# A change to a kernel

A Trainium2 kernel in Tile. Each change is traced through the code before it is run; then its result is given, and at the end why.

## The inputs

From the reference program:

~~~python
D_MODEL = 1024
BATCH = 1
SEQ = 1024
DEPTH = 2
GRID_W = 64
CTX_LEN = 256
N_MIXERS = 4
MIX_CONV = 0
MIX_POOL = 1
MIX_MLA = 2
MIX_CHUNK = 3
BRANCH = D_MODEL
EPS = 1e-6
CONV_WIDTH = 31
POOL_WINDOWS = (2, 4, 8, 16)
POOL_GROUP = BRANCH // len(POOL_WINDOWS)
MLA_HEADS = D_MODEL // 128
MLA_NOPE = 128
MLA_ROPE = 64
MLA_V = 128
MLA_Q_RANK = 3 * D_MODEL // 8
MLA_KV_RANK = D_MODEL // 4
MLA_KVC = MLA_KV_RANK + MLA_ROPE
MLA_SCALE = (MLA_NOPE + MLA_ROPE) ** -0.5
ROPE_THETA = 10000.0
Q_BLOCK = 128
CHUNK = 128
CHUNK_GROUPS = 8
CHUNK_GC = BRANCH // CHUNK_GROUPS
kernel_name = 'hybrid_interleaved_diffusion_block'
_drawn_inputs = setup_inputs
def setup_inputs(seed: int = 0) -> dict:
    key = jax.random.key(seed)
    ks = iter(jax.random.split(key, 40))
    def nrm(shape, s):
        return jax.random.normal(next(ks), shape, jnp.float32) * s
    nA, nB, nC, nD = (_n_layers_of(k) for k in range(N_MIXERS))
    D, E = D_MODEL, BRANCH
    HQK = MLA_HEADS * (MLA_NOPE + MLA_ROPE)
    HKV = MLA_HEADS * (MLA_NOPE + MLA_V)
    HV = MLA_HEADS * MLA_V
    return {
        'x': nrm((BATCH, SEQ, D), 1.0),
        'c': nrm((BATCH, D), 1.0),
        'ctx': nrm((BATCH, CTX_LEN, D), 1.0),
        'c_ctx': nrm((D,), 1.0),
        'norm_g': 1.0 + nrm((DEPTH, D), 0.05),
        'w_mod': nrm((DEPTH, D, 3 * D), 0.5 * D ** -0.5),
        'b_mod': nrm((DEPTH, 3 * D), 0.01),
        'cv_w_in': nrm((nA, D, 3 * E), D ** -0.5),
        'cv_dw': nrm((nA, CONV_WIDTH, E), CONV_WIDTH ** -0.5),
        'cv_db': nrm((nA, E), 0.01),
        'cv_ln_g': 1.0 + nrm((nA, E), 0.05),
        'cv_ln_b': nrm((nA, E), 0.01),
        'cv_w_out': nrm((nA, E, D), E ** -0.5),
        'pl_w_in': nrm((nB, D, 2 * E), D ** -0.5),
        'pl_w_grp': nrm((nB, len(POOL_WINDOWS), POOL_GROUP, POOL_GROUP), POOL_GROUP ** -0.5),
        'pl_scale': 1.0 + nrm((nB, E), 0.05),
        'pl_w_out': nrm((nB, E, D), E ** -0.5),
        'ml_w_in': nrm((nC, D, MLA_KVC + MLA_Q_RANK + HV), D ** -0.5),
        'ml_q_norm': 1.0 + nrm((nC, MLA_Q_RANK), 0.05),
        'ml_kv_norm': 1.0 + nrm((nC, MLA_KV_RANK), 0.05),
        'ml_w_uq': nrm((nC, MLA_Q_RANK, HQK), MLA_Q_RANK ** -0.5),
        'ml_w_ukv': nrm((nC, MLA_KV_RANK, HKV), MLA_KV_RANK ** -0.5),
        'ml_nope_norm': 1.0 + nrm((nC, 2, MLA_NOPE), 0.05),
        'ml_rope_norm': 1.0 + nrm((nC, 2, MLA_ROPE), 0.05),
        'ml_w_out': nrm((nC, HV, D), HV ** -0.5),
        'ch_w_in': nrm((nD, D, 3 * E), D ** -0.5),
        'ch_ln_g': 1.0 + nrm((nD, E), 0.05),
        'ch_ln_b': nrm((nD, E), 0.01),
        'ch_w_s': nrm((nD, CHUNK_GROUPS, CHUNK, CHUNK), CHUNK ** -0.5),
        'ch_b_s': 1.0 + nrm((nD, CHUNK, CHUNK_GROUPS), 0.05),
        'ch_w_out': nrm((nD, E, D), E ** -0.5),
    }
def setup_inputs(seed=0):
    import zlib
    import numpy as np
    out = dict(_drawn_inputs(seed))
    spreads = {}
    factors = {'norm_g': 3.738,
     'b_mod': 6.801,
     'cv_db': 8.0,
     'cv_ln_g': 8.0,
     'cv_ln_b': 33.185,
     'pl_scale': 6.262}
    for name, (base, spread) in spreads.items():
        noise = np.random.default_rng([zlib.crc32(name.encode()), seed]).standard_normal(out[name].shape)
        drawn = base * np.exp(spread * noise) if base else spread * noise
        out[name] = jnp.asarray(drawn.astype(out[name].dtype))
    for name, factor in factors.items():
        out[name] = (out[name] * factor).astype(out[name].dtype)
    return out
~~~

## The kernel

This version passes the check below.

~~~python
from contextlib import ExitStack, contextmanager
from itertools import islice
import concourse.bass as bass
import concourse.tile as tile
from concourse import mybir
from concourse.masks import make_identity
from concourse._compat import with_exitstack
F32 = mybir.dt.float32
F32R = mybir.dt.float32r
AF = mybir.ActivationFunctionType
ALU = mybir.AluOpType
P = 128
D = 1024
L = 1024
KT = 8
HW = 512
TAPS = 31
MID = TAPS // 2
EPS = 1e-6
PAD = 8
FIRST = 4
POOL_CT = ((1, 3, 5), (1, 3, 5, 6, 7))
PAIRS = ((0, 2), (1, 3), (4, 6), (5, 7))
CORD = [ct for p in PAIRS for ct in p]
FILL = (4, 6, 5, 7)
EARLY = 12
MIX_AT = 4
ZORD = ((0, 1, 2, 3, 4, 6, 5, 7), (0, 1, 2, 3, 5, 6, 7, 4))
ZDVE = (2, 1)
HOLD = (4, 4, 4, 4)
GAPS = (2, 3, 1, 3)
LAST = 2
MID_OUT = 6
WE = (0, 1, 0, 1)
WP = 0
TAIL = 8
NA = HW - TAIL
NB = L - NA
V_C, V_G0, V_G1, V_DB, V_LG, V_LB, V_PS, V_BM, V_DW = 0, 1, 2, 3, 4, 5, 6, 7, 13
NV = V_DW + TAPS
AFTER = mybir.DependencyInfo(mybir.DependencyClass.NoSync, mybir.DependencyReason.DATA)
CONVS = [
    [(0, 0), (0, 1), (0, 2), (0, 3), (0, 4)],
    [(0, 5)],
    [(0, 6)],
    [(0, 7)],
    [(1, 0), (1, 1), (1, 2), (1, 3), (1, 4), (1, 5), (1, 6), (1, 7)],
]
@with_exitstack
def hybrid_kernel(ctx, tc, xT, vecs, wm, cv_first, cv_w, cv_wo, pl_w, pl_grp, pl_wo, out):
    nc = tc.nc
    const = ctx.enter_context(tc.tile_pool(name="const", bufs=1))
    S = ctx.enter_context(tc.tile_pool(name="sb", bufs=1))
    PS = ctx.enter_context(tc.tile_pool(name="ps", bufs=1, space=bass.MemoryType.PSUM))
    DR = ctx.enter_context(tc.tile_pool(name="dr", bufs=1, space=bass.MemoryType.DRAM))
    RINGS = {"w": 4, "raw": 4, "sg": 2, "sq": 2, "pr": 2, "vs": 1}
    WIDTH = {"E": 2 * NB, "Z": 2 * (NB + 2 * PAD), "sg": NB + 2 * PAD, "pr": NB}
    LATER = 1 << 20
    tc.cur_priority = 4 * LATER
    pending = []
    @contextmanager
    def priority(shift):
        base = tc.cur_priority
        tc.cur_priority = base + shift
        yield
        tc.cur_priority = base
    def step(n=1):
        for _ in range(n):
            if pending and next(pending[0], None) is None:
                pending.pop(0)
    def unit(tag, name, dt=F32, cols=1024):
        width = WIDTH.get(tag[0], 1024)
        return S.tile([P, width], dt, tag=tag, name=name, bufs=RINGS.get(tag, 1))[:, :cols]
    def half(tag, name, dt=F32, cols=HW):
        return S.tile([P, WIDTH.get(tag, HW)], dt, tag=tag, name=name, bufs=RINGS[tag])[:, :cols]
    def raw(name):
        return unit("raw", name)
    def bank(tag, name):
        return PS.tile([P, HW], F32, tag=tag, name=name, bufs={"mm": 5, "ax": 1, "cv": 2}[tag])
    def mmps(name):
        return bank("mm", name)
    def axps(name):
        return bank("ax", name)
    def hs(h):
        return slice(h * HW, (h + 1) * HW)
    def bl(j):
        return slice(j * P, (j + 1) * P)
    def packed(tags, name):
        res = []
        for j, tag in enumerate(tags):
            u = unit(tag, f"{name}{j}")
            res += [u[:, hs(0)], u[:, hs(1)]]
        return res
    def pair(region, i, name):
        return unit(f"{region}{i}", name + "h", F32R), unit(f"{region}{i + 1}", name + "l", F32R)
    VT = const.tile([P, KT, NV], F32, name="VT")
    nc.sync.dma_start(out=VT, in_=vecs)
    ident = const.tile([P, P], F32, name="ident")
    make_identity(nc, ident)
    ones = const.tile([P, P], F32, name="ones")
    nc.gpsimd.memset(ones, 1.0)
    onesd = const.tile([P, P], F32, name="onesd")
    nc.gpsimd.memset(onesd, 1.0 / D)
    mhalf = const.tile([P, 8], F32, name="mhalf")
    nc.gpsimd.memset(mhalf, -0.5)
    edge, ecol, n_edge = {}, const.tile([P, 32], F32, name="ecol"), 0
    for w in (2, 4, 8, 16):
        lo = n_edge
        for t in range(w // 2):
            nc.gpsimd.memset(ecol[:, n_edge : n_edge + 1], w / (t + w // 2))
            n_edge += 1
        mid = n_edge
        for t in range(L - w // 2 + 1, L):
            nc.gpsimd.memset(ecol[:, n_edge : n_edge + 1], w / (L - t + w // 2))
            n_edge += 1
        edge[w] = (lo, mid, n_edge)
    def vcol(ct, i):
        return VT[:, ct, i : i + 1]
    s_c = const.tile([P, KT], F32, name="s_c")
    nc.scalar.activation(s_c, VT[:, :, V_C], AF.Sigmoid)
    nc.vector.tensor_tensor(out=s_c, in0=s_c, in1=VT[:, :, V_C], op=ALU.mult)
    bsc = const.tile([P, 2, KT], F32, name="bsc")
    for i in range(2):
        nc.vector.tensor_scalar(bsc[:, i, :], VT[:, :, V_BM + 3 * i + 1], 1.0, None, ALU.add)
    def hi_part(hi, src, add=None):
        if add is None:
            return nc.scalar.copy(hi, src)
        return nc.scalar.activation(hi, src, AF.Identity, bias=add)
    def lo_part(hi, lo, src, add=None, eng=nc.vector):
        if add is None:
            return eng.tensor_tensor(out=lo, in0=src, in1=hi.bitcast(F32), op=ALU.subtract)
        return nc.vector.scalar_tensor_tensor(
            out=lo, in0=src, scalar=add, in1=hi.bitcast(F32), op0=ALU.add, op1=ALU.subtract
        )
    def split_to(hi, lo, src, add=None, eng=nc.vector):
        hi_part(hi, src, add)
        lo_part(hi, lo, src, add, eng)
        return hi, lo
    ordered = tc.keep_in_program_order
    @contextmanager
    def behind(instructions):
        with ExitStack() as stack:
            for i in instructions:
                stack.enter_context(tc.issue_after(i.ins))
            yield
    split_done = [None]
    def load_next(out, in_):
        ordered(nc.sync.dma_start(out=out, in_=in_))
    def load_split(src, name, slots=None, load=nc.sync.dma_start, eng=nc.vector):
        r = raw(name)
        load(out=r, in_=src)
        u = pair(*slots, name) if slots else (unit("w", name + "h", F32R), unit("w", name + "l", F32R))
        hi_part(u[0], r)
        split_done[0] = lo_part(*u, r, eng=eng)
        return u
    def mm3(ps, w, r, first, last):
        nc.tensor.matmul(ps, w[0], r[0], start=first, stop=False)
        nc.tensor.matmul(ps, w[0], r[1], start=False, stop=False)
        nc.tensor.matmul(ps, w[1], r[0], start=False, stop=last)
    def cut(pair, sl):
        return pair[0][:, sl], pair[1][:, sl]
    def gemm(ps, w, r, after=(), start=KT // 2):
        for kt in range(KT):
            with behind(after if kt >= start else ()):
                mm3(ps, cut(w, bl(kt)), r[kt], kt == 0, kt == KT - 1)
    def diagonals(dg, cols):
        return nc.vector.tensor_tensor(
            out=dg.rearrange("p (j q) -> p j q", j=4),
            in0=ident.unsqueeze(1).broadcast_to((P, 4, P)),
            in1=cols.unsqueeze(2).broadcast_to((P, 4, P)),
            op=ALU.mult,
        )
    spread_done = [None]
    def rstd_rows(total, name, fill=None):
        vp = axps(f"vp{name}")
        with priority(-LATER):
            for j in range(4):
                nc.tensor.matmul(vp[:, j : j + 1], total[:, bl(j)], ones[:, 0:1], start=True, stop=True)
        ve = S.tile([P, 4], F32, tag="ve", name=f"ve{name}", bufs=2)
        scaled = nc.vector.tensor_scalar(ve, vp[:, 0:4], 1.0 / D, EPS, ALU.mult, ALU.add)
        rs = S.tile([P, 4], F32, tag="vr", name=f"vr{name}", bufs=2)
        nc.gpsimd.tensor_tensor(out=rs, in0=ve, in1=mhalf[:, 0:4], op=ALU.pow)
        rb = axps(f"rb{name}")
        dg = half("sq", f"dg{name}")
        with priority(-LATER):
            spread = diagonals(dg, rs)
            done = nc.tensor.matmul(rb, ones, dg, start=True, stop=True)
        if fill is not None:
            fill(GAPS[2], scaled)
            fill(GAPS[3], spread)
        spread_done[0] = spread
        return rb, done
    def squares(xs, name, eng):
        total = half("vs", f"va{name}")
        def add(i):
            if i == 0:
                nc.scalar.activation(total, xs[i], AF.Square)
                return None
            sq = half("sq", f"sq{name}{i}")
            nc.scalar.activation(sq, xs[i], AF.Square)
            return eng.tensor_tensor(out=total, in0=total, in1=sq, op=ALU.add)
        return total, add
    def dot(w, out, eng):
        if eng is nc.vector:
            eng.scalar_tensor_tensor(
                out=w, in0=w, scalar=1.0, in1=s_row, op0=ALU.mult, op1=ALU.mult, accum_out=out
            )
        else:
            eng.tensor_tensor(out=w, in0=w, in1=s_row, op=ALU.mult)
            nc.scalar.activation(w, w, AF.Copy, accum_out=out)
    def gemv(layer, part, res, eng, after=()):
        for kt in range(KT):
            w = raw(f"wm{layer}{part}{kt}")
            nc.sync.dma_start(out=w, in_=wm[layer, part, kt])
            with behind(after):
                dot(w, res[:, kt : kt + 1], eng)
            if kt < KT - 1:
                yield True
        add = bsc[:, layer, :] if part == 1 else VT[:, :, V_BM + 3 * layer + part]
        nc.vector.tensor_tensor(out=res, in0=res, in1=add, op=ALU.add)
        if part == 1:
            nc.vector.tensor_tensor(out=res, in0=res, in1=VT[:, :, V_G0 + layer], op=ALU.mult)
    xs = [None, None]
    def load_x(h):
        xs[h] = packed([f"{'FZ'[h]}{j}" for j in range(4)], f"x{h}")
        for kt in range(KT):
            load_next(xs[h][kt], xT[bl(kt), hs(h)])
    def norm_x(h):
        total, add = squares(xs[h], f"x{h}", (nc.vector, nc.gpsimd)[h])
        for kt in range(KT):
            last = add(kt)
        return last, rstd_rows(total, f"x{h}")[0]
    a0 = const.tile([P, KT], F32, name="a0")
    sh0 = const.tile([P, KT], F32, name="sh0")
    s_row = const.tile([P, D], F32, name="s_row")
    for h in range(2):
        ps = mmps(f"ps_s{h}")
        dg = half("pr", f"dgs{h}")
        diagonals(dg, s_c[:, 4 * h : 4 * h + 4])
        nc.tensor.matmul(ps, ones, dg, start=True, stop=True)
        nc.scalar.copy(s_row[:, hs(h)], ps)
    def mod_block(kt):
        dots = []
        for part in range(2):
            w = unit("w" if part else "raw", f"wmb{kt}{part}")
            load_next(w, wm[0, part, kt])
            dots.append(S.tile([P, 1], F32, tag=f"dot{part}", name=f"dot{kt}{part}", bufs=2))
            dot(w, dots[part], (nc.gpsimd, nc.vector)[part])
        nc.vector.tensor_tensor(out=sh0[:, kt : kt + 1], in0=dots[0], in1=vcol(kt, V_BM), op=ALU.add)
        nc.vector.tensor_scalar(
            a0[:, kt : kt + 1], dots[1], bsc[:, 0, kt : kt + 1], vcol(kt, V_G0), ALU.add, ALU.mult
        )
    hT = [[None] * KT, [None] * KT]
    hTu, hi_done, h_done = {}, [], []
    def modulate(h, kt):
        x, a, sh = xs[h][kt], a0[:, kt : kt + 1], sh0[:, kt : kt + 1]
        if kt % 2 == 0:
            hTu[h] = pair("EF"[h], kt, f"h{h}{kt}")
        hT[h][kt] = cut(hTu[h], hs(kt % 2))
        if h == 0:
            with behind(h_done[-1:]):
                nc.vector.scalar_tensor_tensor(out=x, in0=x, scalar=a, in1=rbs[0], op0=ALU.mult, op1=ALU.mult)
            hi_done.append(hi_part(hT[h][kt][0], x, sh))
            h_done.append(lo_part(*hT[h][kt], x, sh))
        else:
            (nc.vector, nc.gpsimd)[kt % 2].tensor_tensor(out=x, in0=x, in1=rbs[1], op=ALU.mult)
            nc.scalar.activation(x, x, AF.Identity, scale=a, bias=sh)
            split_to(*hT[h][kt], x)
    ys = [None] * KT
    def gate_ab(ct, h, pa, pb):
        if ys[ct] is None:
            ys[ct] = unit(f"Y{ct}", f"y{ct}")
        sg = half("sg", f"sig{ct}{h}")
        return [
            nc.scalar.activation(sg, pb, AF.Sigmoid),
            nc.vector.tensor_tensor(out=ys[ct][:, hs(h)], in0=pa, in1=sg, op=ALU.mult),
        ]
    load_x(0)
    with priority(-LATER):
        x_done, rb = norm_x(0)
    rbs = [rb, None]
    rb_kept = half("pr", "rbs0")
    nc.scalar.copy(rb_kept[:, :HW], rb)
    w0 = []
    fronts = [(n, ct) for ct in range(FIRST) for n in (1, 0)][:-1]
    pf = {f: bank("cv" if i < 2 else "mm", f"pf{f[0]}{f[1]}") for i, f in enumerate(fronts)}
    def wfirst(kt, n, ct):
        return cut(w0[kt], slice((n * FIRST + ct) * P, (n * FIRST + ct + 1) * P))
    for kt in range(KT):
        with behind([x_done] + hi_done[:1] if kt == 1 else [x_done]):
            mod_block(kt)
            w0.append(
                load_split(
                    cv_first[kt],
                    f"w0{kt}",
                    ("Q", 2 * kt) if kt < 4 else ("Y", 2 * kt - 4) if kt < 7 else None,
                    load_next,
                )
            )
        modulate(0, kt)
        rbs[0] = rb_kept[:, :HW]
        if kt < KT - LAST:
            for (n, ct), ps in pf.items():
                mm3(ps, wfirst(kt, n, ct), hT[0][kt], kt == 0, False)
        if kt == 3:
            load_x(1)
        if kt == 5:
            _, rb = norm_x(1)
            rbs[1] = half("pr", "rbs1")
            nc.scalar.copy(rbs[1], rb)
    for ct in (1, 2, 0, 3):
        for n in (1, 0):
            if (n, ct) in pf:
                for kt in range(KT - LAST, KT):
                    mm3(pf[n, ct], wfirst(kt, n, ct), hT[0][kt], False, kt == KT - 1)
    for ct in (1, 2, 0):
        gated = gate_ab(ct, 0, pf[0, ct], pf[1, ct])
    for kt in range(KT):
        modulate(1, kt)
    gt0, sh1, a1, gt1 = (const.tile([P, KT], F32, name=n) for n in ("gt0", "sh1", "a1", "gt1"))
    early = [gemv(0, 2, gt0, nc.gpsimd), gemv(1, 0, sh1, nc.vector)]
    for i in range(KT):
        with behind(gated if i >= 3 else []):
            for job in early:
                next(job, None)
    pending.append(gemv(1, 1, a1, nc.vector))
    for h, ct in [(0, FIRST - 1)] + [(1, ct) for ct in range(FIRST)]:
        ps = [pf.get((n, ct)) if h == 0 else None for n in range(2)]
        for n in (1, 0):
            if ps[n] is None:
                ps[n] = mmps(f"pg{n}{ct}{h}")
                for kt in range(KT):
                    mm3(ps[n], wfirst(kt, n, ct), hT[h][kt], kt == 0, kt == KT - 1)
        gate_ab(ct, h, ps[0], ps[1])
    zs = [[None] * KT, [None] * KT]
    zu = {}
    def span(h, k):
        s = k - MID
        a, b = max(h * HW, -s), min((h + 1) * HW, L - s)
        return slice(a - h * HW, b - h * HW), slice(a + s, b + s)
    def conv(h, ct, taps=None, count=None):
        with priority(LATER * (1 + h)):
            for _ in islice(taps or conv_taps(h, ct), count):
                pass
    def conv_taps(h, ct):
        y = ys[ct]
        p = [ct in q for q in PAIRS].index(True)
        if (h, p) not in zu:
            zu[h, p] = unit(("Z0", "Z1", "Z2", "Z3", "Y8", "Y9", "Y0", "Y1")[4 * h + p], f"z{h}{p}")
        z = zs[h][ct] = zu[h, p][:, hs(PAIRS[p].index(ct))]
        def dw(k):
            return vcol(ct, V_DW + k)
        order = [MID, MID - 1] + [k for k in range(TAPS) if k not in (MID, MID - 1)]
        if ct in POOL_CT[h]:
            for k in order:
                o, i = span(h, k)
                if k == MID:
                    nc.scalar.activation(z, y[:, i], AF.Identity, scale=dw(k), bias=vcol(ct, V_DB))
                else:
                    pr = half("pr", f"pr{h}{ct}{k}")
                    nc.scalar.activation(pr[:, o], y[:, i], AF.Copy, scale=dw(k))
                    nc.gpsimd.tensor_tensor(out=z[:, o], in0=z[:, o], in1=pr[:, o], op=ALU.add)
                yield
            return
        acc = [bank("cv", f"cv{h}{ct}{j}") for j in range(2)]
        for n, k in enumerate(order):
            o, i = span(h, k)
            a = acc[n % 2]
            if n < 2:
                nc.vector.tensor_scalar(a[:, o], y[:, i], dw(k), None, ALU.mult)
                if o.start:
                    nc.vector.memset(a[:, : o.start], 0.0)
            else:
                nc.vector.scalar_tensor_tensor(
                    out=a[:, o], in0=y[:, i], scalar=dw(k), in1=a[:, o], op0=ALU.mult, op1=ALU.add
                )
            yield
        nc.scalar.activation(z, acc[0], AF.Identity, bias=vcol(ct, V_DB))
        nc.vector.tensor_tensor(out=z, in0=z, in1=acc[1], op=ALU.add)
    for ct in range(FIRST, KT):
        wb = load_split(cv_w[KT + ct], f"wb{ct}")
        step(2)
        wa = load_split(cv_w[ct], f"wa{ct}")
        step(2)
        ps = {}
        for h in range(2):
            for n, w in ((1, wb), (0, wa)):
                ps[n, h] = mmps(f"ps{n}{ct}{h}")
                gemm(ps[n, h], w, hT[h])
            gate_ab(ct, h, ps[0, h], ps[1, h])
        for job in CONVS[ct - FIRST]:
            conv(*job)
    sgd = [[DR.tile([P, 1024], F32, name=f"sgd{h}{j}") for j in range(4)] for h in range(2)]
    def gate_g(ct, halves, after=(), start=KT // 2):
        wg = load_split(cv_w[2 * KT + ct], f"wg{ct}{halves[0]}")
        for h in halves:
            ps = mmps(f"psg{ct}{h}")
            gemm(ps, wg, hT[h], after, start)
            s = half("sg", f"sgw{ct}{h}")
            nc.scalar.activation(s, ps, AF.Silu)
            i = CORD.index(ct)
            nc.sync.dma_start(out=sgd[h][i // 2][:, hs(i % 2)], in_=s)
    for ct in CORD[:6]:
        gate_g(ct, (0,) if ct in FILL else (0, 1))
    sums_done = [None, None]
    def layernorm(h, fill=None):
        z = [zs[h][ct] for ct in CORD]
        zsum = half("vs", f"zsum{h}")
        first, *others = [zs[h][ct] for ct in ZORD[h]]
        for i, v in enumerate(others):
            eng = nc.vector if i >= KT - 1 - ZDVE[h] else nc.gpsimd
            last = eng.tensor_tensor(out=zsum, in0=zsum if i else first, in1=v, op=ALU.add)
            if eng is nc.gpsimd:
                sums_done[h] = last
        mu = axps(f"mu{h}")
        with priority(-LATER):
            nc.tensor.matmul(mu, onesd, zsum, start=True, stop=True)
        if fill is not None:
            fill(GAPS[0], last)
        total = half("vs", f"va{h}")
        for i in range(KT):
            nc.vector.tensor_tensor(out=z[i], in0=z[i], in1=mu, op=ALU.subtract)
            if i == 0:
                nc.scalar.activation(total, z[i], AF.Square)
                continue
            sq = half("pr" if h and i % 2 else "sq", f"sqz{h}{i}")
            if h == 0 and i % 2:
                nc.vector.tensor_tensor(out=sq, in0=z[i], in1=z[i], op=ALU.mult)
            else:
                nc.scalar.activation(sq, z[i], AF.Square)
            added = nc.vector.tensor_tensor(out=total, in0=total, in1=sq[:, :HW], op=ALU.add)
        if fill is not None:
            fill(GAPS[1], added)
        return z, *rstd_rows(total, f"z{h}", fill)
    def gate_norm(h, z, rb):
        y1, gates = [], []
        for p in range(KT // 2):
            gates.append(unit(("Q6", "Q7", "Y2", "Y4")[2 * h + p % 2], f"sgr{h}{p}"))
            nc.sync.dma_start(out=gates[p], in_=sgd[h][p])
            u = pair("E", 2 * p, f"y1{h}{p}")
            y1 += [cut(u, hs(j)) for j in range(2)]
        for i in range(-2, KT):
            if i >= 0:
                ordered(nc.vector.tensor_tensor(out=z[i], in0=z[i], in1=gates[i // 2][:, hs(i % 2)], op=ALU.mult))
                ordered(nc.vector.tensor_copy(y1[i][0], z[i]))
                end = ordered(lo_part(*y1[i], z[i]))
            if i + 2 < KT:
                ct, v = CORD[i + 2], z[i + 2]
                mul = nc.vector.tensor_tensor(out=v, in0=v, in1=rb, op=ALU.mult)
                if i > -2:
                    ordered(mul)
                last = nc.scalar.activation(v, v, AF.Silu, scale=vcol(ct, V_LG), bias=vcol(ct, V_LB))
        return y1, [last, end]
    x1d = [DR.tile([P, L], F32, name=f"x1d{m}") for m in range(KT)]
    def out_half(h, y1, ws, done):
        group = len(ws)
        x1 = packed([f"Z{j}" for j in range(4)], f"xr{h}")
        for m in range(KT):
            nc.sync.dma_start(out=x1[m], in_=xT[bl(m), hs(h)])
        total, add = squares(x1, f"y{h}", nc.vector)
        def finish(m, ps):
            nc.vector.scalar_tensor_tensor(
                out=x1[m], in0=ps, scalar=gt0[:, m : m + 1], in1=x1[m], op0=ALU.mult, op1=ALU.add
            )
            nc.sync.dma_start(out=x1d[m][:, hs(h)], in_=x1[m])
            add(m)
        pss = [mmps(f"pso{h}{m}") for m in range(group)]
        for i, kt in enumerate(CORD):
            for m in range(group):
                mm3(pss[m], cut(ws[m], bl(kt)), y1[i], i == 0, i == KT - 1)
        for m in range(group):
            finish(m, pss[m])
        for m in range(group, KT):
            with behind(done if h == 0 and m < group + 2 else []):
                w = load_split(cv_wo[m], f"wo{h}{m}", eng=(nc.vector, nc.gpsimd)[h])
            ps = mmps(f"pso{h}{m}")
            for i, kt in enumerate(CORD):
                mm3(ps, cut(w, bl(kt)), y1[i], i == 0, i == KT - 1)
            finish(m, ps)
        return x1, total
    def h2_half(h, x1, total, region, first):
        rb, rb_done = rstd_rows(total, f"y{h}")
        res = []
        for kt in range(KT + 1):
            if kt < KT:
                if kt % 2 == 0:
                    u = pair(region, first + kt, f"h2{h}{kt}")
                x = x1[kt]
                mul = nc.vector.scalar_tensor_tensor(
                    out=x, in0=x, scalar=a1[:, kt : kt + 1], in1=rb, op0=ALU.mult, op1=ALU.mult
                )
                if kt:
                    ordered(mul)
                res.append(cut(u, hs(kt % 2)))
                hi_part(res[kt][0], x, sh1[:, kt : kt + 1])
            if kt:
                end = ordered(lo_part(*res[kt - 1], x1[kt - 1], sh1[:, kt - 1 : kt]))
        return res, end, rb_done
    ws = [load_split(cv_wo[m], f"wo0{m}", ("Q", 2 * m)) for m in range(3)]
    step(100)
    early_taps = conv_taps(1, 0)
    def fill(count, ins):
        with behind([ins]):
            conv(1, 0, early_taps, count)
    z, rb, rb_done = layernorm(0, fill)
    gate_g(CORD[6], (0,), [rb_done], HOLD[0])
    gate_g(CORD[7], (0,), [rb_done], 0)
    y1, done = gate_norm(0, z, rb)
    with behind(done[1:]):
        conv(1, 0, early_taps)
        for ct in (1, 3):
            conv(1, ct)
        taps = conv_taps(1, 2)
        conv(1, 2, taps, EARLY)
    x1, total = out_half(0, y1, ws, done)
    h2_0, h2_done, rb_done = h2_half(0, x1, total, "Q", 0)
    for ct in FILL:
        gate_g(ct, (1,), [rb_done] if ct == FILL[-1] else [], HOLD[1])
    vtail = const.tile([P, KT, 2 * PAD], F32, name="vtail")
    qtail = const.tile([P, KT, TAIL], F32, name="qtail")
    pieces = [[slice(0, NA)], [slice(0, NB // 2), slice(NB // 2, NB)]]
    count = [NA, NB]
    lo_at = [HW, NB]
    y2, first_q = [[], []], [None, None]
    def hi_lo(u, part):
        return u[:, : count[part]], u[:, lo_at[part] : lo_at[part] + count[part]]
    def window_mean(ct, part, v, s):
        w, n = 2 << (ct // 2), count[part]
        m = n + 2 * PAD - 1
        nc.vector.tensor_tensor(out=s[:, :m], in0=v[:, :m], in1=v[:, 1 : m + 1], op=ALU.add)
        step = 2
        while step < w:
            m -= step
            nc.vector.tensor_tensor(out=s[:, :m], in0=s[:, :m], in1=s[:, step : step + m], op=ALU.add)
            step *= 2
        lo, mid, hi = edge[w]
        b = PAD - w // 2
        if part == 0:
            e, f = slice(b, b + mid - lo), slice(lo, mid)
        else:
            e, f = slice(b + n - (hi - mid), b + n), slice(mid, hi)
        if f.stop > f.start:
            nc.gpsimd.tensor_tensor(out=s[:, e], in0=s[:, e], in1=ecol[:, f], op=ALU.mult)
        s = s[:, b : b + n]
        nc.vector.scalar_tensor_tensor(
            out=s, in0=s, scalar=1.0 / w, in1=v[:, PAD : PAD + n], op0=ALU.mult, op1=ALU.subtract
        )
        return split_to(*hi_lo(unit(f"Z{1 + ct % 2}", f"pd{ct}{part}", F32R, 2 * lo_at[part]), part), s)
    def layer1_group(g, part, h2, early=()):
        n = count[part]
        wide = n + 2 * PAD
        r = raw(f"gr{g}{part}")[:, :HW]
        nc.sync.dma_start(out=r, in_=pl_grp[:, hs(g)])
        u = unit(f"Y{((3, 5), (0, 1))[part][g % 2]}", f"grs{g}{part}", F32R)
        gr = split_to(*cut((u, u[:, HW:]), slice(0, HW)), r)
        sums = unit("Z0", f"s{g}{part}", cols=WIDTH["Z"])
        gate = unit("Z3", f"q{g}{part}", cols=WIDTH["Z"])
        pd, sg, psv = [], [], []
        if g == 0:
            ws = early[:2] or [load_split(pl_w[ct], f"wv{ct}{part}") for ct in range(2)]
            psv = [mmps(f"psv{ct}{part}") for ct in range(2)]
            for kt in range(KT):
                for w, ps in zip(ws, psv):
                    mm3(ps, cut(w, bl(kt)), h2[kt], kt == 0, kt == KT - 1)
        for j in range(2):
            ct = 2 * g + j
            if g:
                step(2)
                w = load_split(pl_w[ct], f"wv{ct}{part}", eng=nc.gpsimd if part and g else nc.vector)
                psv.append(mmps(f"psv{ct}{part}"))
                gemm(psv[j], w, h2)
            v = half("sg", f"v{ct}{part}", cols=wide)
            if part == 0:
                nc.gpsimd.memset(v[:, :PAD], 0.0)
            else:
                nc.gpsimd.tensor_copy(v[:, : 2 * PAD], vtail[:, ct, :])
                nc.gpsimd.memset(v[:, wide - PAD :], 0.0)
            at = PAD if part == 0 else 2 * PAD
            nc.scalar.copy(v[:, at : at + HW], psv[j])
            if part == 0:
                nc.gpsimd.tensor_copy(vtail[:, ct, :], v[:, HW - PAD : HW + PAD])
            pd.append(window_mean(ct, part, v, sums[:, j * wide : (j + 1) * wide]))
        for j in range(2):
            ct = 2 * g + j
            if g == 0 and early:
                w = early[2 + j]
            else:
                w = load_split(pl_w[KT + ct], f"wq{ct}{part}", eng=nc.gpsimd if part and g else nc.vector)
            if ct == 1:
                first_q[part] = split_done[0]
            if g:
                step()
            ps = mmps(f"psq{ct}{part}")
            gemm(ps, w, h2)
            q = gate[:, j * NB : (j + 1) * NB]
            at = 0 if part == 0 else TAIL
            if part:
                nc.gpsimd.tensor_copy(q[:, :TAIL], qtail[:, ct, :])
            nc.scalar.activation(q[:, at : at + HW], ps, AF.Silu)
            if part == 0:
                nc.gpsimd.tensor_copy(qtail[:, ct, :], q[:, NA:HW])
            sg.append(q[:, :n])
        return g, part, gr, pd, sg
    def layer1_mix(g, part, gr, pd, sg):
        for m in range(2):
            ct = 2 * g + m
            for i, piece in enumerate(pieces[part]):
                ps = bank(("mm", "cv")[part], f"psy{ct}{part}{i}")[:, : piece.stop - piece.start]
                for k in range(2):
                    c0 = k * 256 + m * P
                    mm3(ps, cut(gr, slice(c0, c0 + P)), cut(pd[k], piece), k == 0, k == 1)
                nc.vector.scalar_tensor_tensor(
                    out=sg[m][:, piece], in0=ps, scalar=vcol(ct, V_PS), in1=sg[m][:, piece], op0=ALU.mult, op1=ALU.mult
                )
            u = unit(f"{'FE'[part]}{ct}", f"y2{ct}{part}", F32R, 2 * lo_at[part])
            y2[part].append(split_to(*hi_lo(u, part), sg[m]))
    def layer1_out(part, ms, ahead=(), last=None, after=(), start=KT // 2):
        at = part * NA
        def finish(m, pss):
            xt = half("pr", f"xf{m}{part}", cols=count[part])
            nc.sync.dma_start(out=xt, in_=x1d[m][:, at : at + count[part]])
            for ps, piece in zip(pss, pieces[part]):
                nc.vector.scalar_tensor_tensor(
                    out=xt[:, piece], in0=ps, scalar=gt1[:, m : m + 1], in1=xt[:, piece], op0=ALU.mult, op1=ALU.add
                )
            nc.sync.dma_start(out=out[bl(m), at : at + count[part]], in_=xt)
        def banks(m):
            return [
                mmps(f"psf{m}{part}{i}")[:, : piece.stop - piece.start] for i, piece in enumerate(pieces[part])
            ]
        if ahead:
            pss = [banks(m) for m in ms[: len(ahead)]]
            for kt in range(KT):
                if kt == MIX_AT:
                    layer1_mix(*last)
                for w, ps in zip(ahead, pss):
                    for p, piece in zip(ps, pieces[part]):
                        mm3(p, cut(w, bl(kt)), cut(y2[part][kt], piece), kt == 0, kt == KT - 1)
            for i, (m, ps) in enumerate(zip(ms, pss)):
                with behind(spread_done if part == 0 and i >= 2 else []):
                    finish(m, ps)
        for m in ms[len(ahead) :]:
            w = load_split(pl_wo[m], f"wp{m}{part}", eng=nc.gpsimd)
            ps = banks(m)
            for p, piece in zip(ps, pieces[part]):
                gemm(p, w, [cut(y, piece) for y in y2[part]], after, start)
            finish(m, ps)
    pending.append(gemv(1, 2, gt1, nc.vector))
    ahead = []
    for g in range(4):
        if g:
            layer1_mix(*group)
        group = layer1_group(g, 0, h2_0)
        if g == 0:
            with behind([first_q[0]]):
                conv(1, 2, taps)
                for ct in range(4, KT):
                    conv(1, ct)
        if g:
            ahead += [load_split(pl_wo[m], f"wp{m}0", ("E", 2 * m)) for m in ((0,), (1,), (2, 3))[g - 1]]
    step(100)
    z, rb, rb_done = layernorm(1)
    layer1_out(0, range(MID_OUT - 1), ahead, group)
    layer1_out(0, [MID_OUT - 1], (), None, [rb_done], HOLD[2])
    y1, done = gate_norm(1, z, rb)
    with behind([sums_done[1]]):
        ws = [load_split(cv_wo[m], f"wo1{m}", ("Q", 2 * m), eng=nc.gpsimd) for m in range(4)]
    x1, total = out_half(1, y1, ws, done)
    early = []
    def load_early(n):
        for i in range(n):
            k = len(early)
            w = (pl_w[k], pl_w[k], pl_w[KT + k - 2], pl_w[KT + k - 2])[k]
            early.append(load_split(w, f"we{k}", ("Q", 2 * k), eng=(nc.vector, nc.gpsimd)[WE[k]]))
    load_early(WP)
    h2_1, _, rb_done = h2_half(1, x1, total, "Y", 2)
    for m in range(MID_OUT, KT):
        layer1_out(0, [m], (), None, [rb_done] if m == KT - 1 else [], HOLD[3])
    load_early(4 - len(early))
    for g in range(4):
        if g:
            layer1_mix(*group)
        group = layer1_group(g, 1, h2_1, early)
    ahead = [load_split(pl_wo[m], f"wp{m}1", ("Q", 4 + 2 * m)) for m in range(2)]
    layer1_out(1, range(KT), ahead, group)
def kernel(**inputs):
    import numpy as np
    import concourse.bacc as bacc
    from concourse.bass_utils import run_bass_kernel_spmd as run
    g = {k: np.asarray(v) for k, v in inputs.items()}
    def cols(v):
        return v.reshape(-1, KT, P).transpose(2, 1, 0)
    def tiles(w):
        k, n = w.shape
        return w.reshape(k // P, P, n // P, P).transpose(2, 1, 0, 3).reshape(n // P, P, k)
    vecs = np.concatenate(
        [
            cols(v)
            for v in (
                g["c"], g["norm_g"], g["cv_db"], g["cv_ln_g"], g["cv_ln_b"], g["pl_scale"], g["b_mod"], g["cv_dw"][0]
            )
        ],
        axis=2,
    )
    wf = g["cv_w_in"][0].reshape(KT, P, 3, D)[:, :, :2, : FIRST * P]
    arrays = {
        "xT": g["x"][0].T,
        "vecs": vecs,
        "wm": g["w_mod"].transpose(0, 2, 1).reshape(2, 3, KT, P, D),
        "cv_first": wf.reshape(KT, P, 2 * FIRST * P),
        "cv_w": tiles(g["cv_w_in"][0]),
        "cv_wo": tiles(g["cv_w_out"][0]),
        "pl_w": tiles(g["pl_w_in"][0]),
        "pl_grp": g["pl_w_grp"][0].reshape(4, 2, P, 256).transpose(2, 0, 1, 3).reshape(P, 2048),
        "pl_wo": tiles(g["pl_w_out"][0]),
    }
    arrays = {k: np.ascontiguousarray(v) for k, v in arrays.items()}
    nc = bacc.Bacc("TRN2", target_bir_lowering=False, num_devices=1)
    args = [
        nc.dram_tensor(f"in_{k}", v.shape, mybir.dt.from_np(v.dtype), kind="ExternalInput").ap()
        for k, v in arrays.items()
    ]
    out = nc.dram_tensor("out_yT", (D, L), F32, kind="ExternalOutput").ap()
    with tile.TileContext(nc, schedule_with_timeline_sim=True) as tc:
        hybrid_kernel(tc, *args, out)
    r = run(nc, [{f"in_{k}": v for k, v in arrays.items()}], core_ids=[0])
    return np.ascontiguousarray(r.results[0]["out_yT"].T).reshape(1, L, D)
~~~

## The check

Each version is built for the chip and then run in the instruction-level simulator with its race detector on. The run must end, and the outputs must be finite and agree with the reference within bounds. A version can fail by a data race, a semaphore race, a deadlock, NaN or inf, wrong values, a read of memory that it has not written, or a refusal by the build. The simulator fills memory that was never written with NaN and refuses most reads of bytes that still belong to an earlier tile. Tile gives a tile its slot at its first write; tiles of one tag take their slots in the order in which the code first writes them, while other ready work may be reordered; a deadlock over slots is found when the kernel is built.

## Change 1, to the kernel above

~~~diff
--- before.py
+++ after.py
@@ -31,8 +31,11 @@
 GAPS = (2, 3, 1, 3)
 LAST = 2
 MID_OUT = 6
-WE = (0, 1, 0, 1)
-WP = 0
+WE = ((0, 0, 0, 0), (0, 1, 0, 1))
+W0 = 0
+SLOTS = ((("Y", 8), ("Y", 0)), tuple(("Q", 2 * k) for k in range(4)))
+G1 = 0
+PSY = ("mm", "cv")
 TAIL = 8
 NA = HW - TAIL
 NB = L - NA
@@ -471,7 +474,7 @@
         for m in range(group):
             finish(m, pss[m])
         for m in range(group, KT):
-            with behind(done if h == 0 and m < group + 2 else []):
+            with behind([] if m >= group + 2 else done if h == 0 else spread_done if G1 else []):
                 w = load_split(cv_wo[m], f"wo{h}{m}", eng=(nc.vector, nc.gpsimd)[h])
             ps = mmps(f"pso{h}{m}")
             for i, kt in enumerate(CORD):
@@ -513,9 +516,20 @@
         taps = conv_taps(1, 2)
         conv(1, 2, taps, EARLY)
     x1, total = out_half(0, y1, ws, done)
+    def load_early(part):
+        return [
+            load_split(pl_w[(0, 1, KT, KT + 1)[k]], f"we{k}{part}", SLOTS[part][k], eng=(nc.vector, nc.gpsimd)[e])
+            for k, e in enumerate(WE[part][: len(SLOTS[part])])
+        ]
+    if W0 == 0:
+        early = load_early(0)
     h2_0, h2_done, rb_done = h2_half(0, x1, total, "Q", 0)
+    if W0 == 1:
+        early = load_early(0)
     for ct in FILL:
         gate_g(ct, (1,), [rb_done] if ct == FILL[-1] else [], HOLD[1])
+    if W0 == 2:
+        early = load_early(0)
     vtail = const.tile([P, KT, 2 * PAD], F32, name="vtail")
     qtail = const.tile([P, KT, TAIL], F32, name="qtail")
     pieces = [[slice(0, NA)], [slice(0, NB // 2), slice(NB // 2, NB)]]
@@ -582,7 +596,7 @@
             pd.append(window_mean(ct, part, v, sums[:, j * wide : (j + 1) * wide]))
         for j in range(2):
             ct = 2 * g + j
-            if g == 0 and early:
+            if g == 0 and len(early) > 2:
                 w = early[2 + j]
             else:
                 w = load_split(pl_w[KT + ct], f"wq{ct}{part}", eng=nc.gpsimd if part and g else nc.vector)
@@ -605,7 +619,7 @@
         for m in range(2):
             ct = 2 * g + m
             for i, piece in enumerate(pieces[part]):
-                ps = bank(("mm", "cv")[part], f"psy{ct}{part}{i}")[:, : piece.stop - piece.start]
+                ps = bank(PSY[part], f"psy{ct}{part}{i}")[:, : piece.stop - piece.start]
                 for k in range(2):
                     c0 = k * 256 + m * P
                     mm3(ps, cut(gr, slice(c0, c0 + P)), cut(pd[k], piece), k == 0, k == 1)
@@ -650,7 +664,7 @@
     for g in range(4):
         if g:
             layer1_mix(*group)
-        group = layer1_group(g, 0, h2_0)
+        group = layer1_group(g, 0, h2_0, early)
         if g == 0:
             with behind([first_q[0]]):
                 conv(1, 2, taps)
@@ -666,17 +680,10 @@
     with behind([sums_done[1]]):
         ws = [load_split(cv_wo[m], f"wo1{m}", ("Q", 2 * m), eng=nc.gpsimd) for m in range(4)]
     x1, total = out_half(1, y1, ws, done)
-    early = []
-    def load_early(n):
-        for i in range(n):
-            k = len(early)
-            w = (pl_w[k], pl_w[k], pl_w[KT + k - 2], pl_w[KT + k - 2])[k]
-            early.append(load_split(w, f"we{k}", ("Q", 2 * k), eng=(nc.vector, nc.gpsimd)[WE[k]]))
-    load_early(WP)
     h2_1, _, rb_done = h2_half(1, x1, total, "Y", 2)
     for m in range(MID_OUT, KT):
         layer1_out(0, [m], (), None, [rb_done] if m == KT - 1 else [], HOLD[3])
-    load_early(4 - len(early))
+    early = load_early(1)
     for g in range(4):
         if g:
             layer1_mix(*group)
~~~

### Trace

1. The diff, hunk by hunk.
 - Constants: `WE` becomes two tuples. `W0 = 0`, `SLOTS`, `G1 = 0` and `PSY = ("mm", "cv")` are new, and `WP` goes.
 - `out_half`: the `behind` list of the later `cv_wo` loads is rewritten.
 - After `out_half(0, ...)`: a new `load_early(part)`, called with part 0 before `h2_half(0, ...)`. It writes SBUF tags Y8, Y9, Y0 and Y1, and the "raw" ring.
 - `layer1_group`: the test for `early[2 + j]` becomes `len(early) > 2`.
 - `layer1_mix`: the bank tag comes from `PSY`.
 - Part-0 loop: `layer1_group(g, 0, h2_0, early)` now receives `early`.
 - Part 1: the old `load_early` goes, and `early = load_early(1)` stands after the last `layer1_out(0, ...)` calls, using Q0 to Q7.

2. `out_half`: for h = 0, m = 3 and 4 (group 3) give `done`, and m >= 5 gives `[]`, as before. For h = 1, group is 4; m = 4 and 5 reach `spread_done if G1 else []`, which is `[]` with `G1 = 0`. Nothing changes here.

3. `PSY[part]` yields "mm" for part 0 and "cv" for part 1, the same as the literal it replaces. Closed.

4. Part 1 of `load_early`: k = 0..3 index `pl_w` at 0, 1, 8, 9. The old form used `pl_w[0], pl_w[1], pl_w[KT + 0], pl_w[KT + 1]`, the same tiles. The slots are ("Q", 0), ("Q", 2), ("Q", 4), ("Q", 6), and the engines 0, 1, 0, 1. With `WP = 0`, the old code also loaded all four after the `layer1_out` loop. The length is 4, so `len(early) > 2` holds and `early[2 + j]` exists for j = 0, 1. Unchanged.

5. Part 0 of `load_early`: `WE[0][:2]` is (0, 0), so two loads follow, both with `nc.vector` for the low half. k = 0 loads `pl_w[0]` into `pair("Y", 8)`, tiles on tags Y8 and Y9. k = 1 loads `pl_w[1]` into `pair("Y", 0)`, tags Y0 and Y1. Each tile is [128, 1024] F32R. `WIDTH.get("Y", 1024)` is 1024, so the sizes fit the tags and no space is added. In `layer1_group(0, 0, ...)`, `ws = early[:2]` has both weights, and `len(early) > 2` is false, so `wq0` and `wq1` load normally and `first_q[0]` is still set. The indices are sound.

6. Who owns Y8, Y9, Y0 and Y1 at that point? `RINGS.get(tag, 1)` gives each of them one slot. `conv_taps` contains `("Z0", "Z1", "Z2", "Z3", "Y8", "Y9", "Y0", "Y1")[4 * h + p]`. For h = 1 the pairs p = 0, 1, 2, 3 sit on Y8, Y9, Y0, Y1. With `PAIRS = ((0, 2), (1, 3), (4, 6), (5, 7))`, Y8 holds z of channel tiles 0 and 2 for the second half, and Y9 holds 1 and 3.

7. When are those first written? `CONVS` entry 4 lists the h = 1 convs, but `CONVS[ct - FIRST]` with ct = 4..7 reaches only entries 0 to 3. So h = 1 begins with `early_taps = conv_taps(1, 0)`, driven by `fill` in `layernorm(0, fill)`. `conv(1, 0, early_taps)` then finishes tile 0, where `nc.scalar.activation(z, acc[0], ...)` writes z into Y8. Channel 0 is not in `POOL_CT[1]`, so that write is at the end of the taps. The loop `for ct in (1, 3): conv(1, ct)` writes Y9. All this is in the code ahead of `out_half(0, ...)`, hence ahead of `load_early(0)`. The unit z10 therefore takes Y8 first, and we00's high tile queues second; likewise z11 and the low tile on Y9.

8. When is z10 released? Its remaining accessors are `conv(1, 2, taps)` after group 0 of part 0, `layernorm(1)`, and `gate_norm(1, z, rb)`, whose last reads are `nc.vector.tensor_copy(y1[i][0], z[i])` and `lo_part(*y1[i], z[i])`. `CORD` is 0, 2, 1, 3, 4, 6, 5, 7, so i = 0 and 1 are in Y8 and i = 2 and 3 in Y9. The slot can pass to we00 only after these run.

9. Could those accessors simply be scheduled earlier, since ready work may be reordered? The question is whether any depends on we00. `gate_norm(1)` writes y1 into `pair("E", 2 * p, ...)`; for p = 0 that is E0 and E1. The prior tiles there are `load_split(pl_wo[m], f"wp{m}0", ("E", 2 * m))` with m = 0, also E0 and E1, written earlier in the code order. They are released only after `layer1_out(0, range(MID_OUT - 1), ahead, group)` runs its matmuls, which read `cut(w, bl(kt))` with `y2[part][kt]` for kt = 0..7.

10. Where does `y2[0][0]` come from? `layer1_mix` of group 0 computes it from `pd` and `sg`. `pd[0]` comes from `window_mean` on v, which is copied from `psv[0]`. That bank is filled by `mm3(ps, cut(w, bl(kt)), h2[kt], ...)` with w = `early[0]`, the tile we00 on Y8 and Y9. The chain closes: we00 waits for z10 and z11 to be released; their last reads wait for E0 and E1; those wait for the part-0 output matmuls; those wait for `y2[0][0]`; and that waits for we00.

11. A second closing path exists through `layernorm(1)`: it needs every zs[1], and `behind([first_q[0]])` places the VectorE work of the rest of the h = 1 convs after the low half of wq1. Step 10 is already a cycle through data and slots, so this path is not needed.

12. The Y0/Y1 load: we10 takes Y0 and Y1 after the last reads of ys[0] and ys[1], in `conv(1, 0)` and `conv(1, 1)`, both already issued. z12 and z13 come later in code order, at `conv(1, 4)` and `conv(1, 5)`, and wait for the psv matmuls to release we10. Alone this is a forward chain, but those matmuls alternate we00 and we10, so it inherits the stall.

13. Is it instead a read of overwritten bytes? Single-slot tags make the scheduler hold the write until release, so z10 is not overwritten. There is no uncovered access and no race, only a wait that cannot end.

14. Forecast: the pieces outside part 0 are equal to the old code. The early weight pair on Y8/Y9 displaces live second-half conv results whose last use lies downstream of the weight itself. The cycle holds on every order that respects first-write order per tag, so the build should find a slot deadlock before any value is computed.

Verdict before the run: it deadlocks (chance of passing: 3 in 100).

### Result

The version deadlocked.

~~~text
DeadlockException: Deadlock detected!
Tile pr151_3327 (needed by I-3328, InstActivation from kernel.py::364) is waiting for a slot of tag 'pr' of pool 'sb' (bufs=2); all of that tag's slots are held by pr150_3324, pr1514_3321.
Tile we00h_2926 (needed by I-2928, InstTensorCopy from kernel.py::130) is waiting for a slot of tag 'Y8' of pool 'sb' (bufs=1); all of that tag's slots are held by z10_2242.
Tile z13_3319 (needed by I-3320, InstActivation from kernel.py::361) is waiting for a slot of tag 'Y1' of pool 'sb' (bufs=1); all of that tag's slots are held by we10l_2933.
Tile z12_3283 (needed by I-3411, InstActivation from kernel.py::361) is waiting for a slot of tag 'Y0' of pool 'sb' (bufs=1); all of that tag's slots are held by we10h_2932.
Tile grs10_3617 (needed by I-3618, InstTensorCopy from kernel.py::130) is waiting for a slot of tag 'Y5' of pool 'sb' (bufs=1); all of that tag's slots are held by y5_1423.
Tile v20_3659 (needed by I-3660, InstMemset from kernel.py::588) is waiting for a slot of tag 'sg' of pool 'sb' (bufs=2); all of that tag's slots are held by v00_3176, v10_3186.
Tile wv20h_3630 (needed by I-3632, InstTensorCopy from kernel.py::130) is waiting for a slot of tag 'w' of pool 'sb' (bufs=4); all of that tag's slots are held by wq00h_3198, wq00l_3199, wq10h_3231, wq10l_3232.
Tile wq20_3718 (needed by I-3719, InstDMACopy from kernel.py::154) is waiting for a slot of tag 'raw' of pool 'sb' (bufs=4); all of that tag's slots are held by gr10_3615, we00_2924, wv20_3628, wv30_3676.
Tile sgr12_4455 (needed by I-4456, InstDMACopy from kernel.py::442) is waiting for a slot of tag 'Y2' of pool 'sb' (bufs=1); all of that tag's slots are held by sgr10_4447.
Tile sgr13_4459 (needed by I-4460, InstDMACopy from kernel.py::442) is waiting for a slot of tag 'Y4' of pool 'sb' (bufs=1); all of that tag's slots are held by sgr11_4451.
If the tiles on a line above must be live at the same time, raise bufs= for their tag or give some of them another tag.
[cut]
~~~

## Trying a fix

Step 10 found it: we00h_2926 waits for Y8, held by z10_2242, whose last reads lie downstream of we00. A repair needs a pair free until group 0's psv matmuls; E4 and E5 are, between y1 of half 0 and wp20. The message is cut.

~~~diff
--- before.py
+++ after.py
@@ -34,5 +34,5 @@
 WE = ((0, 0, 0, 0), (0, 1, 0, 1))
 W0 = 0
-SLOTS = ((("Y", 8), ("Y", 0)), tuple(("Q", 2 * k) for k in range(4)))
+SLOTS = ((("E", 4), ("Y", 0)), tuple(("Q", 2 * k) for k in range(4)))
 G1 = 0
 PSY = ("mm", "cv")
~~~

The prior owner of E4 and E5 is y1 of half 0, last read by out_half(0); the next is wp20, loaded at g == 3, after group 0. Neither needs a later tile. E tiles are 2 * NB = 1040 columns wide, so 1024 fit without new space. we10 stays on Y0 and Y1, where z12 and z13 need only the psv matmuls. The remaining risk is another ring wait that the first deadlock hid. Chance of passing: 90 in 100.

The patched version passed the check.

The pass confirms that moving the first early pair to E4 and E5 cures the deadlock for the check; the patched version was not run on a chip. Both early loads stay. The first split now waits for `out_half(0)`'s last reads of y1 on E4 and E5. For their slots z12 and z13 need only the psv matmuls; the convs that write them also need their y tiles and stand under `behind([first_q[0]])`. The other hunks were not tested alone.

## Why change 1 failed

The deciding rule, settled with the check, is that a tile gets its slot at its first write, in code order per tag, after the holder's last access. Before the change, `layer1_group` loaded both part-0 value weights into the four-slot "w" ring, whose earlier tiles were free without any second-half z being read, so z10 could keep its tag until `gate_norm(1, z, rb)`.

On a chip. The build stops while the instructions are being ordered, so no program exists and nothing reaches a chip.

The trace in hindsight. Steps 6 to 10 decided it. The message shows the Y8 link; the E0/E1 link is from the code.

Step 11 names a wrong link. The wait in `behind([first_q[0]])` was met: wq10 holds "w" slots in the message and no longer a "raw" slot. A second loop through `layernorm(1)` does exist, but through we10 on Y0 and Y1, which step 12 treats. Its claim that we10 inherits the stall holds by the tag rule: psv10 and psv00 are both on "mm", and psv10 is first written after psv00, which needs we00. In the patched version we10 keeps Y0 and Y1 and the check passes, so that pair was blocked by we00 alone.

To carry over. When a tile is moved onto a tag, or its first write is moved within one, list the tile whose slot it must take, find every access that tile still has, and check whether any of them depends on the new tile, through data or through the slots of other tags.
